# Finer-grained layer norms, with the x1 transposes, modulation and router logits pipelined by 512-column quarter, and the output stored in quarters

A Trainium2 kernel in raw Bass, reviewed for correctness before it was run.

## The reference

~~~python
import math
import jax, jax.numpy as jnp
from jax import lax
import numpy as np
D_MODEL = 2048
BATCH = 1
SEQ = 256
DEPTH = 1
N_ATT_HEADS = 8
HEAD_DIM = 128
ATT_WIDTH = N_ATT_HEADS * HEAD_DIM
DILATED_PATTERNS = ((128, 1), (512, 4), (2048, 16))
ATT_BLOCK = 128
N_SGU_GROUPS = 8
SGU_WIDTH = 1024
SGU_GROUP_DIM = SGU_WIDTH // N_SGU_GROUPS
SGU_CHUNK = 128
N_BRANCHES = 2
BRANCH_WIDTH = 1024
IN_COLS = 3 * ATT_WIDTH + 2 * SGU_WIDTH + N_BRANCHES * D_MODEL
N_REL_BUCKETS = 32
REL_MAX_DISTANCE = 2048
N_EXPERTS = 16
N_EXPERT_GROUPS = 4
EXPERTS_PER_GROUP = N_EXPERTS // N_EXPERT_GROUPS
TOP_K = 2
D_EXPERT = 1024
DEEPNORM_ALPHA = (2 * DEPTH) ** 0.25
DEEPNORM_BETA = (8 * DEPTH) ** -0.25
LN_EPS = 1e-5
N_MOD = 6
kernel_name = "hybrid_dilated_sgu_grouped_moe_deepnorm"
def layer_norm(x, g, b):
    xf = x.astype(jnp.float32)
    mu = xf.mean(-1, keepdims=True)
    var = jnp.mean(jnp.square(xf - mu), -1, keepdims=True)
    return ((xf - mu) * lax.rsqrt(var + LN_EPS)).astype(x.dtype) * g + b
def t5_causal_bucket(dist):
    max_exact = N_REL_BUCKETS // 2
    d_f = jnp.maximum(dist, 1).astype(jnp.float32)
    large = max_exact + (jnp.log(d_f / max_exact) / math.log(REL_MAX_DISTANCE / max_exact)
                         * (N_REL_BUCKETS - max_exact)).astype(jnp.int32)
    large = jnp.minimum(large, N_REL_BUCKETS - 1)
    return jnp.where(dist < max_exact, dist, large)
def dilated_window_attention(q, k, v, rel_bias, window, dilation):
    B, S, H, E = q.shape
    L = S // dilation
    span = window // dilation
    nb = -(-L // ATT_BLOCK)
    Lp = nb * ATT_BLOCK
    def to_classes(t):
        t = t.reshape(B, L, dilation, H, E).transpose(0, 2, 1, 3, 4)
        return jnp.pad(t, ((0, 0), (0, 0), (0, Lp - L), (0, 0), (0, 0)))
    qc, kc, vc = to_classes(q), to_classes(k), to_classes(v)
    qb = qc.reshape(B, dilation, nb, ATT_BLOCK, H, E)
    def windows(t):
        tp = jnp.pad(t, ((0, 0), (0, 0), (ATT_BLOCK, 0), (0, 0), (0, 0)))
        tp = tp.reshape(B, dilation, nb + 1, ATT_BLOCK, H, E)
        return jnp.concatenate([tp[:, :, :-1], tp[:, :, 1:]], axis=3)
    kw, vw = windows(kc), windows(vc)
    q_loc = jnp.arange(ATT_BLOCK)[:, None]
    k_loc = jnp.arange(2 * ATT_BLOCK)[None, :]
    delta = q_loc + ATT_BLOCK - k_loc
    band = (delta >= 0) & (delta <= span)
    bucket = t5_causal_bucket(jnp.maximum(delta, 0) * dilation)
    bias = jnp.transpose(rel_bias[bucket], (2, 0, 1)).astype(jnp.float32)
    k_abs = (jnp.arange(nb)[:, None] - 1) * ATT_BLOCK + k_loc
    mask = band[None] & (k_abs >= 0)[:, None, :]
    s = jnp.einsum('brnqhe,brnkhe->brnhqk', qb, kw).astype(jnp.float32) * (E ** -0.5) + bias
    s = jnp.where(mask[:, None], s, -jnp.inf)
    m = s.max(-1, keepdims=True)
    p = jnp.exp(s - m)
    denom = p.sum(-1, keepdims=True)
    o = jnp.einsum('brnhqk,brnkhe->brnqhe', (p / denom).astype(v.dtype), vw)
    lse = (m + jnp.log(denom))[..., 0]
    o = o.reshape(B, dilation, Lp, H, E)[:, :, :L].transpose(0, 2, 1, 3, 4).reshape(B, S, H, E)
    lse = lse.transpose(0, 1, 2, 4, 3).reshape(B, dilation, Lp, H)[:, :, :L]
    lse = lse.transpose(0, 2, 1, 3).reshape(B, S, H)
    return o, lse
def dilated_mixture(q, k, v, rel_bias):
    outs, lses = [], []
    for window, dilation in DILATED_PATTERNS:
        o, lse = dilated_window_attention(q, k, v, rel_bias, window, dilation)
        outs.append(o)
        lses.append(lse)
    wts = jax.nn.softmax(jnp.stack(lses, 0), axis=0)
    o = jnp.einsum('pbsh,pbshe->bshe', wts, jnp.stack(outs, 0).astype(jnp.float32))
    return o.astype(q.dtype)
def spatial_gating(z, ln_g, ln_b, w_s, b_s):
    B, S, _ = z.shape
    z = jax.nn.gelu(z)
    u, v = jnp.split(z, 2, axis=-1)
    nc = S // SGU_CHUNK
    v = v.reshape(B, nc, SGU_CHUNK, N_SGU_GROUPS, SGU_GROUP_DIM)
    v = layer_norm(v, ln_g.reshape(N_SGU_GROUPS, SGU_GROUP_DIM), ln_b.reshape(N_SGU_GROUPS, SGU_GROUP_DIM))
    causal = jnp.tril(jnp.ones((SGU_CHUNK, SGU_CHUNK), dtype=bool))
    w = jnp.where(causal[None], w_s, 0).astype(v.dtype)
    mixed = jnp.einsum('gts,bnsge->bntge', w, v) + b_s.T[:, :, None]
    return u * mixed.reshape(B, S, SGU_WIDTH)
def grouped_moe(h, router_w, router_b, w_gate, w_up, w_down):
    B, S, D = h.shape
    t = h.reshape(-1, D)
    logits = (t @ router_w).astype(jnp.float32) + router_b
    aff = jax.nn.softmax(logits, axis=-1)
    aff_g = aff.reshape(-1, N_EXPERT_GROUPS, EXPERTS_PER_GROUP)
    group_score = lax.top_k(aff_g, TOP_K)[0].sum(-1)
    best_group = jnp.argmax(group_score, axis=-1)
    in_group = jax.nn.one_hot(best_group, N_EXPERT_GROUPS, dtype=jnp.bool_)[:, :, None]
    masked = jnp.where(in_group, aff_g, -1.0).reshape(-1, N_EXPERTS)
    top_val, top_idx = lax.top_k(masked, TOP_K)
    top_w = top_val / top_val.sum(-1, keepdims=True)
    combine = jnp.sum(jax.nn.one_hot(top_idx, N_EXPERTS, dtype=jnp.float32) * top_w[..., None], axis=1)
    combine = combine.astype(t.dtype)
    y = jnp.zeros_like(t)
    for e in range(N_EXPERTS):
        hid = jax.nn.silu(t @ w_gate[e]) * (t @ w_up[e])
        y = y + combine[:, e:e + 1] * (hid @ w_down[e])
    return y.reshape(B, S, D)
def setup_inputs(seed: int = 0) -> dict:
    key = jax.random.key(seed)
    ks = jax.random.split(key, 24)
    nrm = lambda k, shape, s: jax.random.normal(k, shape, jnp.float32) * s
    D, L = D_MODEL, DEPTH
    return {
        'x': nrm(ks[0], (BATCH, SEQ, D), 1.0),
        'c': nrm(ks[1], (BATCH, D), 1.0),
        'rel_bias': nrm(ks[2], (N_REL_BUCKETS, N_ATT_HEADS), 0.5),
        'router_w': nrm(ks[3], (D, N_EXPERTS), D ** -0.5),
        'router_b': nrm(ks[4], (N_EXPERTS,), 0.01),
        'ada_w': nrm(ks[5], (L, D, N_MOD * D), D ** -0.5),
        'ada_b': nrm(ks[6], (L, N_MOD * D), 0.02),
        'w_in': nrm(ks[7], (L, D, IN_COLS), D ** -0.5),
        'sgu_ln_g': 1.0 + nrm(ks[8], (L, SGU_WIDTH), 0.02),
        'sgu_ln_b': nrm(ks[9], (L, SGU_WIDTH), 0.02),
        'sgu_w': nrm(ks[10], (L, N_SGU_GROUPS, SGU_CHUNK, SGU_CHUNK), SGU_CHUNK ** -0.5),
        'sgu_b': 1.0 + nrm(ks[11], (L, N_SGU_GROUPS, SGU_CHUNK), 0.02),
        'w_branch': nrm(ks[12], (L, N_BRANCHES, BRANCH_WIDTH, D), BRANCH_WIDTH ** -0.5),
        'w_out': nrm(ks[13], (L, D, D), DEEPNORM_BETA * D ** -0.5),
        'ln1_g': 1.0 + nrm(ks[14], (L, D), 0.02),
        'ln1_b': nrm(ks[15], (L, D), 0.02),
        'ln2_g': 1.0 + nrm(ks[16], (L, D), 0.02),
        'ln2_b': nrm(ks[17], (L, D), 0.02),
        'exp_w_gate': nrm(ks[18], (L, N_EXPERTS, D, D_EXPERT), D ** -0.5),
        'exp_w_up': nrm(ks[19], (L, N_EXPERTS, D, D_EXPERT), D ** -0.5),
        'exp_w_down': nrm(ks[20], (L, N_EXPERTS, D_EXPERT, D), DEEPNORM_BETA * D_EXPERT ** -0.5),
    }
def reference(x, c, rel_bias, router_w, router_b, ada_w, ada_b, w_in, sgu_ln_g, sgu_ln_b,
              sgu_w, sgu_b, w_branch, w_out, ln1_g, ln1_b, ln2_g, ln2_b,
              exp_w_gate, exp_w_up, exp_w_down):
    B, S, D = x.shape
    cond = jax.nn.silu(c)
    for l in range(DEPTH):
        mod = cond @ ada_w[l] + ada_b[l]
        sh1, sc1, g1, sh2, sc2, g2 = jnp.split(mod[:, None, :], N_MOD, axis=-1)
        xm = x * (1 + sc1) + sh1
        proj = xm @ w_in[l]
        q, k, v, z, gate_logits = jnp.split(
            proj, [ATT_WIDTH, 2 * ATT_WIDTH, 3 * ATT_WIDTH, 3 * ATT_WIDTH + 2 * SGU_WIDTH], axis=-1)
        hs = (B, S, N_ATT_HEADS, HEAD_DIM)
        y_att = dilated_mixture(q.reshape(hs), k.reshape(hs), v.reshape(hs), rel_bias)
        y_att = y_att.reshape(B, S, ATT_WIDTH)
        y_sgu = spatial_gating(z, sgu_ln_g[l], sgu_ln_b[l], sgu_w[l], sgu_b[l])
        branches = jnp.einsum('bspw,pwd->bspd', jnp.stack([y_att, y_sgu], axis=2), w_branch[l])
        gates = jax.nn.sigmoid(gate_logits.reshape(B, S, N_BRANCHES, D))
        mix = jnp.sum(gates * branches, axis=2) @ w_out[l]
        x = layer_norm(DEEPNORM_ALPHA * x + g1 * mix, ln1_g[l], ln1_b[l])
        hm = x * (1 + sc2) + sh2
        f = grouped_moe(hm, router_w, router_b, exp_w_gate[l], exp_w_up[l], exp_w_down[l])
        x = layer_norm(DEEPNORM_ALPHA * x + g2 * f, ln2_g[l], ln2_b[l])
    return x
_drawn_inputs = setup_inputs
def setup_inputs(seed=0):
    import zlib
    import numpy as np
    out = dict(_drawn_inputs(seed))
    spreads = {}
    factors = {'router_b': 8.0,
     'sgu_ln_g': 3.626,
     'sgu_ln_b': 8.0,
     'sgu_b': 3.578,
     'ln2_g': 2.903,
     'ln2_b': 2.827}
    for name, (base, spread) in spreads.items():
        noise = np.random.default_rng([zlib.crc32(name.encode()), seed]).standard_normal(out[name].shape)
        drawn = base * np.exp(spread * noise) if base else spread * noise
        out[name] = __import__('jax').numpy.asarray(drawn.astype(out[name].dtype))
    for name, factor in factors.items():
        out[name] = (out[name] * factor).astype(out[name].dtype)
    return out
~~~

## The kernel before

This version passed the check below.

Parts that the change does not touch are left out, as marked.

~~~python
from contextlib import ExitStack
import concourse.bass as bass
from concourse import mybir
F32 = mybir.dt.float32
I32 = mybir.dt.int32
ALU = mybir.AluOpType
ACT = mybir.ActivationFunctionType
AX_X = mybir.AxisListType.X
P = 128
D = 2048
T = 256
TT = T // P
KC = D // P
H = 8
G = 8
MOD = 6
NE = 16
NG = 4
F = 1024
PATTERNS = ((128, 1), (512, 4), (2048, 16))
BUCKETS = 32
ALPHA = 2.0 ** 0.25
EPS = 1e-5
QSCALE = float(P) ** -0.5
UW = 512
RING = 3
SLOT = KC * UW
CAP = 64
EXTRA = {1: (64, 32, 2), 2: (96, 32, 3), 3: (128, 64, 4), 4: (192, 64, 7)}
LEVELS = ((1,), (2,), (3, 4))
GRP = 4
TOE = 384
FAR = 1024.0
W_UNITS = ([("v", 0), ("v", 1), ("z", 0), ("q", 0), ("q", 1), ("k", 0), ("k", 1), ("u", 0), ("u", 1), ("z", 1)]
           + [(kind, j) for j in range(4) for kind in ("gate0", "gate1", "branch")]
           + [("out", j) for j in range(4)])
IN_COL = {"q": 0, "k": 1024, "v": 2048, "u": 3072, "z": 4096, "gate0": 5120, "gate1": 7168}
SH1, SC1, G1, SH2, SC2, G2 = range(MOD)
ADA_UNITS = [(m, j) for j in range(4) for m in (SC1, SH1)] + [(m, j) for m in (G1, SC2, SH2, G2) for j in range(4)]
ADA_FIRST = 8
BY_ROWS = 3
STREAM = []
# ... lines 43 to 48 left out
AT = {u: n for n, u in enumerate(STREAM)}
NFRONT = len(STREAM)
NW = len(W_UNITS)
E_UNITS = 6
JOBS = [(i, m) for i, (kind, _) in enumerate(W_UNITS) for m in range(4 if kind == "branch" else 2)]
JOB = {im: n for n, im in enumerate(JOBS)}
# ... lines 55 to 60 left out
SCHEDULE = []
ADA_ROWS = {(1, 0): range(0, 6), (1, 1): range(6, 12), (0, 0): range(12, KC)}
# ... lines 63 to 93 left out
BANK_JOBS = 4 + 4 * GRP
def program(nc, x_tok_d, x_T_d, c_T_d, rel_bias_d, router_w_d, router_b_d, ada_w_d, ada_b_d, w_in_d,
            sgu_g_d, sgu_b_d, sgu_wT_d, sgu_bias_d, w_branch_d, w_out_d, ln1_g_d, ln1_b_d, ln2_g_d, ln2_b_d,
            w_gate_d, w_up_d, w_down_d, square_d, slots_d, buckets_d, out_d):
    with ExitStack() as ctx:
        def sb(name, cols, dt=F32, parts=P):
            return ctx.enter_context(nc.sbuf_tensor(name, [parts, cols], dt))
        def sem(name):
            return ctx.enter_context(nc.semaphore(name))
# ... lines 103 to 129 left out
        psum = [ctx.enter_context(nc.psum_tensor(f"bank{i}", [P, 512], F32)) for i in range(8)]
# ... lines 131 to 200 left out
        toe_dram = nc.dram_tensor("toe_dram", (H, P, TOE), F32, kind="Internal")
# ... lines 202 to 301 left out
        def _(sp):
            sp.dma_start(cT[:, :], c_T_d).then_inc(s_c, 16)
            for n, (kind, i) in enumerate(STREAM):
                if n >= RING and kind != "rows":
                    unit_used(sp, n - RING)
                if kind == "rows":
                    for part, (dst, kind, width) in enumerate(zip(row_parts(n), ("v", "z"), (2 * UW, UW))):
                        if i > 0:
                            sp.wait_ge(rows_used, 2 * (i - 1) + part + 1)
                        rows = w_in_d[i * UW:(i + 1) * UW, IN_COL[kind]:IN_COL[kind] + width]
                        sp.dma_start(dst, rows.rearrange("(k p) n -> p k n", p=P)).then_inc(loaded[n % RING], 16)
                    continue
                if kind == "ada":
# ... lines 315 to 323 left out
                for h in range(2):
                    rows = src[h * 1024:(h + 1) * 1024, col:col + UW].rearrange("(k p) n -> p k n", p=P)
                    sp.dma_start(dst[:, 8 * h:8 * h + 8, :], rows).then_inc(loaded[n % RING], 16)
            def load_unit(g, t):
                e, s = g * GRP + t // E_UNITS, t % E_UNITS
                n = NFRONT + t
                for h in range(2):
# ... lines 331 to 334 left out
                    else:
                        q = s - 4
                        dst = slot(n).rearrange("p (k n) -> p k n", k=8)[:, 4 * h:4 * h + 4, :]
                        src = w_down_d[bass.ds(e, 1), h * 512:(h + 1) * 512, q * 1024:(q + 1) * 1024]
                    sp.dma_start(dst, src.rearrange("o (k p) n -> p (o k) n", p=P)).then_inc(loaded[n % RING], 16)
            def unit_multiplied(g, t):
                ne, s = g * GRP + t // E_UNITS, t % E_UNITS
                done = (used_ac, h_full, used_ac, h_full, y_full, y_full)[s]
                sp.wait_ge(done, ne * 2 + (1, 1, 2, 2, 1, 2)[s])
                sp.sem_inc(slot_freed, 1)
            for t in range(RING):
                unit_used(sp, NFRONT + t - RING)
                load_unit(0, t)
            units = GRP * E_UNITS
            with sp.Fori(0, NE // GRP - 1) as g:
                for t in range(units):
                    unit_multiplied(g, t)
                    load_unit(g, t + RING)
            for t in range(units - RING):
                unit_multiplied(NE // GRP - 1, t)
                load_unit(NE // GRP - 1, t + RING)
            unit_multiplied(NE // GRP - 1, units - RING)
            sp.dma_start(ln2g, ln2_g_d.to_broadcast([P, D])).then_inc(s_ln2, 16)
            sp.dma_start(ln2b, ln2_b_d.to_broadcast([P, D])).then_inc(s_ln2, 16)
            for a in range(TT):
                sp.wait_ge(out_ready, a + 1)
                sp.dma_start(out_d[a * P:(a + 1) * P, :], acc[:, a, :]).then_inc(s_out, 16)
            sp.wait_ge(s_out, 16 * TT)
        @block.gpsimd
        def _(pool):
            pool.memset(eps[:, :], EPS).then_inc(s_ones, 1)
            pool.memset(ones[:, :], 1.0).then_inc(s_ones, 1)
            pool.memset(cond_pad[:, :], 0.0).then_inc(s_pad, 1)
            pool.wait_ge(s_sguw, 16)
            w3 = sgu_wT[:, :].rearrange("p (g t) -> p g t", g=G)
            pool.affine_select(out=w3, in_=w3, compare_op=ALU.is_ge, fill=0.0, base=0,
                               pattern=[[0, G], [1, P]], channel_multiplier=-1).then_inc(causal, 1)
        def sum_bank(x, a, c):
            spare = psum[4] if x == 4 else psum[EXTRA[x][2]]
            four = (psum[6], psum[7], psum[5], spare)
            if strips(x) == 4:
                if a is None:
                    return four[c][:, :].rearrange("p (a n) -> p a n", a=TT)
                return four[c][:, a * 256:(a + 1) * 256]
            return four[2 * a + c][:, :]
        def joined(eng, name, count, extra, total):
            def level(n):
                xs = LEVELS[n]
                with eng.If(count > EXTRA[xs[0]][0]):
# ... lines 384 to 398 left out
        def expert_pe(pe, mm, g, le, count):
# ... lines 400 to 402 left out
            def gate_up(x, j, half):
                w = slot(NFRONT + le * E_UNITS + 2 * j + half).rearrange("p (k u n) -> p k u n", k=8, u=2)
                n, m = P // strips(x), 512 // strips(x)
                for k in range(8):
                    for c in range(strips(x)):
                        last = nc.tensor.matmul(bank_of(x, j)[n * c:n * c + n, 0:2 * m], tokens(x, 8 * half + k),
                                                w[:, k, :, m * c:m * c + m],
                                                start=(half == 0 and k == 0), stop=(half == 1 and k == 7),
                                                tile_position=(0, n * c), skip_group_check=True)
                return last
            def down(x, q, ks):
                w = slot(NFRONT + le * E_UNITS + 4 + q).rearrange("p (k n) -> p k n", k=8)
                n, m = P // strips(x), 1024 // strips(x)
                for k in ks:
                    for c in range(strips(x)):
                        last = nc.tensor.matmul(bank_of(x, q)[n * c:n * c + n, 0:m], hidT[x][:, k, :],
                                                w[:, k, m * c:m * c + m], start=(k == 0), stop=(k == 7),
                                                tile_position=(0, n * c), skip_group_check=True)
# ... lines 421 to 429 left out
            def extra(sec):
                def run(x):
                    xp, xa, xd = x_pe[x], x_act[x], x_dve[x]
                    R, C = rounds(x), strips(x)
# ... lines 434 to 538 left out
        def _(pe):
            def mm(out, lhsT, rhs, start, stop):
                return nc.tensor.matmul(out, lhsT, rhs, start=start, stop=stop)
            def ada_step(a):
# ... lines 543 to 572 left out
            for r in range(4):
# ... lines 574 to 580 left out
                if r == 0:
                    pe.wait_ge(s_rel, 32)
                    pe.wait_ge(s_relone, 1)
                    mm(psum[5][0:H, 0:TOE], rel[:, :], buckets, True, True).then_inc(s_toep, 1)
                    pe.wait_ge(s_toer, 1)
                unit_loaded(pe, AT["rows", r])
                pe.wait_ge(xm_ready, r + 1)
                wv, wz = row_parts(AT["rows", r])
                for i in range(BY_ROWS):
                    w = wz if i == 2 else wv[:, :, i * UW:(i + 1) * UW]
                    for m in range(TT):
# ... lines 592 to 596 left out
                        elif m == TT - 1 and i > 0:
                            last.then_inc(rows_used, 1)
            def part(i, m, h):
                kind, j = W_UNITS[i]
                n, job = AT[("w", i)], JOB[i, m]
# ... lines 602 to 612 left out
                if kind == "branch":
                    src = attT if h == 0 else uT
                    for k in range(8):
                        last = mm(bank[:, h * T:(h + 1) * T], w[:, 8 * h + k, m * P:(m + 1) * P], src[:, k, :],
                                  k == 0, k == 7)
                elif kind in ("v", "z", "out"):
                    src = mixT if kind == "out" else xmT
                    for k in range(8 * h, 8 * h + 8):
                        last = mm(bank[:, :], src[:, k, m * P:(m + 1) * P], w[:, k, :], k == 0, k == KC - 1)
                else:
                    c = 2 * m + h
                    for k in range(KC):
                        last = mm(bank[:, h * T:(h + 1) * T], w[:, k, c * P:(c + 1) * P], xmT[:, k, :],
                                  k == 0, k == KC - 1)
                if h == 1:
                    last.then_inc(job_full, 1)
            def att(s):
                if s < H:
                    if s == 0:
                        pe.wait_ge(act_emptied, 14)
                    else:
                        pe.wait_ge(sc_taken, s)
                    mm(psum[4][:, 0:P], qT[:, s, 0:P], kT[:, s, 0:P], True, True)
                    mm(psum[4][:, P:3 * P], qT[:, s, P:T], kT[:, s, :], True, True).then_inc(sc_full, 1)
                if 1 <= s <= H:
                    pe.wait_ge(p_norm, s)
# ... lines 639 to 641 left out
                    for b in range(3):
                        last = nc.tensor.transpose(psum[5][:, b * P:(b + 1) * P], pr[:, b * P:(b + 1) * P], ident)
                    last.then_inc(pt_full, 1)
                if s >= 2:
# ... lines 646 to 648 left out
                        pe.wait_ge(o_taken, h)
                    ptb = pTs[h % 2]
                    mm(psum[6][:, 0:T], v[:, 0, h * P:(h + 1) * P], ptb[:, 0:T], True, False)
                    mm(psum[6][:, P:T], v[:, 1, h * P:(h + 1) * P], ptb[:, T:3 * P], False, True).then_inc(o_full, 1)
            def mix(m):
                a = m // 2
                if m == 0:
                    pe.wait_ge(z_ready, 1)
                    pe.wait_ge(causal, 1)
                    pe.wait_ge(pt_taken, H)
                    pe.wait_ge(o_taken, H)
                    pe.wait_ge(sc_taken, H)
                if m == 3:
                    pe.wait_ge(mix_taken, 1)
                bank = psum[4 + m % 3]
                for q in range(4):
                    grp = 4 * (m % 2) + q
                    out = bank[:, q * P:(q + 1) * P]
                    mm(out, zv[:, a, grp * P:(grp + 1) * P], sgu_wT[:, grp * P:(grp + 1) * P], True, False)
                    last = mm(out, ident[0:G, grp:grp + 1].to_broadcast([G, P]), sgu_bias[:, :], False, True)
                last.then_inc(mix_full, 1)
            for step in SCHEDULE:
                if step[0] == "part":
                    part(*step[1:])
                elif step[0] == "att":
                    att(step[1])
                elif step[0] == "ada":
                    ada_step(step[1])
                elif step[0] == "mix":
                    mix(step[1])
            pe.wait_ge(s_router, 48)
            for a in range(TT):
                pe.wait_ge(x1_ready, a + 1)
                for m in range(4):
                    if a > 0:
                        pe.wait_ge(xt_taken[m % 2], m // 2 + 1)
                    for kk in range(4):
                        k = 4 * m + kk
                        last = nc.tensor.transpose(psum[4 + m][:, kk * P:(kk + 1) * P], x1[:, a, k * P:(k + 1) * P], ident)
                    last.then_inc(xt_full, 1)
                for k in range(KC):
                    if k % 4 == 0:
                        m = k // 4
                        pe.wait_ge(xt_taken[m % 2], 2 * a + m // 2 + 1)
                    last = mm(psum[a][0:NE, 0:P], router_w[:, k * NE:(k + 1) * NE], hmT[:, k, a * P:(a + 1) * P],
                              k == 0, k == KC - 1)
                last.then_inc(lg_full, 1)
            pe.wait_ge(lg_copied, TT)
            for a in range(TT):
                last = nc.tensor.transpose(psum[4][:, a * NE:(a + 1) * NE], lgT[:, a * P:(a + 1) * P], ident[0:NE, 0:NE])
            last.then_inc(lg_turned, 1)
            pe.wait_ge(mask_ready, 1)
            mm(psum[5][:, 0:NE], upper, mask[:, 0:NE], True, True)
            mm(psum[5][:, NE:2 * NE], ones[:, :], mask[:, 0:NE], True, False)
            mm(psum[5][:, NE:2 * NE], upper, mask[:, NE:2 * NE], False, True)
            mm(psum[5][:, 2 * NE:3 * NE], ones[:, :], mask[:, 0:NE], True, False)
            mm(psum[5][:, 2 * NE:3 * NE], ones[:, :], mask[:, NE:2 * NE], False, True).then_inc(place_full, 1)
            pe.wait_ge(routed, 1)
            with pe.Fori(0, NE // GRP) as g:
                pe.wait_ge(hot_ready, g + 1)
                for m in range(KC // 2):
                    b = m % 2
                    pe.wait_ge(m_taken[b], g * BANK_JOBS + m // 2 + 1)
                    for kk in range(2):
                        k = 2 * m + kk
                        for a in range(TT):
                            last = mm(psum[6 + b][:, kk * T:(kk + 1) * T], x1[:, a, k * P:(k + 1) * P],
                                      hot[:, a, :, :].rearrange("p e s -> p (e s)"), a == 0, a == TT - 1)
                    last.then_inc(m_full[b], 1)
                for le in range(GRP):
                    count = pe.value_load(counts[0:1, bass.ds(g * GRP + le, 1)], min_val=0, max_val=T)
                    expert_pe(pe, mm, g, le, count)
        def expert_act(act, g, le, count):
            ne = g * GRP + le
            def take_turned(x, j):
                C = strips(x)
# ... lines 725 to 768 left out
        def _(act):
# ... lines 770 to 828 left out
            def ada_take(a):
# ... lines 830 to 833 left out
                elif m == G2:
                    c, q = j % 2, j // 2
                    half = slice(64 * c, 64 * c + 64)
                    act.activation(g2x[half, q * UW:(q + 1) * UW], psum[7][half, :], ACT.Copy)
                    for i in range(2):
                        strip = slice(64 * c + 32 * i, 64 * c + 32 * i + 32)
                        ins = act.activation(g2n[strip, q * 256:(q + 1) * 256], psum[7][strip, i * 256:(i + 1) * 256],
                                             ACT.Copy)
                else:
                    col = (2 if m == SC2 else 3) * KC + 4 * j
                    ins = act.activation(modcol[:, col:col + 4], psum[7][:, 0:4], ACT.Copy)
                ins.then_inc(ada_outa, 1)
            def att(s):
                if s < H:
                    pr = prob[s % 2]
                    act.wait_ge(s_max, s + 1)
                    act.activation(pr[:, 0:P], pr[:, 0:P], ACT.Exp, bias=nmax2[s % 2][:, 0:1],
                                   accum_out=rsum2[s % 2][:, 0:1])
                    act.activation(pr[:, P:3 * P], pr[:, P:3 * P], ACT.Exp, bias=nmax2[s % 2][:, 1:2],
                                   accum_out=rsum2[s % 2][:, 1:2]).then_inc(s_exp, 1)
                if s >= 2:
                    act.wait_ge(o_full, s - 1)
                    act.activation(attT[:, s - 2, :], psum[6][:, 0:T], ACT.Copy).then_inc(o_taken, 1)
            for i in range(BY_ROWS):
                for m in range(TT):
                    evict(i, m)
            for step in SCHEDULE:
                if step[0] == "part" and step[3] == 1 and not by_dve(JOB[step[1], step[2]]):
                    evict(step[1], step[2])
                elif step[0] == "att":
                    att(step[1])
                elif step[0] == "ada":
                    ada_take(step[1])
                elif step[0] == "norm":
                    act.wait_ge(z_var, 1)
                    act.activation(zrstd, zmv[:, :, 1], ACT.Sqrt, bias=eps[:, :]).then_inc(z_std, 1)
                if step == ("mix", 3):
                    act.wait_ge(sc_taken, H)
                    act.wait_ge(z_ready, 1)
                    load(x1, x_tok_d.rearrange("(a p) d -> p a d", p=P), s_x)
                    act.wait_ge(mix_full, 4)
                    load(ln1g, ln1_g_d.to_broadcast([P, D]), s_ln1)
            act.wait_ge(job_full, JOB[W_UNITS.index(("branch", 3)), 3] + 1)
            load(ln1b, ln1_b_d.to_broadcast([P, D]), s_ln1)
            def roots(first):
                for a in range(TT):
                    act.wait_ge(l_var, first + a + 1)
                    act.activation(lrstd[:, a:a + 1], lmv[:, a, 1:2], ACT.Sqrt, bias=eps[:, :]).then_inc(l_std, 1)
            def modulate(a, m):
                act.wait_ge(xt_full, 4 * a + m + 1)
                for kk in range(4):
                    k = 4 * m + kk
                    ins = act.activation(hmT[:, k, a * P:(a + 1) * P], psum[4 + m][:, kk * P:(kk + 1) * P], ACT.Identity,
                                         scale=modcol[:, 2 * KC + k:2 * KC + k + 1],
                                         bias=modcol[:, 3 * KC + k:3 * KC + k + 1])
                ins.then_inc(xt_taken[0], 1)
            roots(0)
            act.wait_ge(s_sc2, 1)
            for a in range(TT):
                for m in (0, 2):
                    modulate(a, m)
                act.wait_ge(lg_full, a + 1)
                act.activation(lgT[:, a * P:(a + 1) * P], psum[a][0:NE, 0:P], ACT.Copy).then_inc(lg_copied, 1)
            act.wait_ge(lg_sub, 1)
            act.activation(aff, aff, ACT.Exp).then_inc(lg_exp, 1)
            for a in range(TT):
                act.activation(acc[:, a, :], x1[:, a, :], ACT.Copy, scale=ALPHA).then_inc(acc_ready, 1)
            act.wait_ge(routed, 1)
            with act.Fori(0, NE // GRP) as g:
                for m in range(KC // 2):
                    b = m % 2
                    act.wait_ge(m_full[b], g * BANK_JOBS + m // 2 + 1)
                    for kk in range(2):
                        k = 2 * m + kk
                        ins = act.activation(xe[:, k, :], psum[6 + b][:, kk * T:(kk + 1) * T], ACT.Identity,
                                             scale=modcol[:, 2 * KC + k:2 * KC + k + 1],
                                             bias=modcol[:, 3 * KC + k:3 * KC + k + 1])
                    ins.then_inc(m_taken[b], 1)
                for le in range(GRP):
                    count = act.value_load(counts[0:1, bass.ds(g * GRP + le, 1)], min_val=0, max_val=T)
                    expert_act(act, g, le, count)
            roots(TT)
        @block.vector
        def _(dve):
            links = [0]
            def link(ins):
                links[0] += 1
                ins.then_inc(link_dve, 1)
                dve.wait_ge(link_dve, links[0])
            link(dve.memset(rel[BUCKETS:BUCKETS + 1, :], 1.0))
            dve.sem_inc(s_relone, 1)
            dve.wait_ge(s_cond, 1)
            def scaled(x, gamma, beta, a, first, done):
                dve.wait_ge(l_std, first + a + 1)
                link(dve.reciprocal(lrstd[:, a:a + 1], lrstd[:, a:a + 1]))
                link(dve.tensor_scalar(x[:, a, :], x[:, a, :], lmv[:, a, 0:1], lrstd[:, a:a + 1],
                                       ALU.subtract, ALU.mult))
                link(dve.tensor_tensor(x[:, a, :], x[:, a, :], gamma, ALU.mult))
                dve.tensor_tensor(x[:, a, :], x[:, a, :], beta, ALU.add).then_inc(done, 1)
            def ada_take(a):
                m, j = ADA_UNITS[a]
                dve.wait_ge(ada_sum, a + 1)
                dst = modcol[:, (0 if m == SC1 else KC) + 4 * j:(0 if m == SC1 else KC) + 4 * j + 4]
                ins = dve.tensor_scalar(dst, psum[7][:, 0:4], 1.0 if m == SC1 else 0.0, None, ALU.add)
                ins.then_inc(ada_out, 1)
                if m == SH1:
                    dve.wait_ge(ada_out, a + 1)
                    dve.wait_ge(s_xT, 64)
                    for k in range(4 * j, 4 * j + 4):
                        ins = dve.tensor_scalar(xmT[:, k, :], xmT[:, k, :], modcol[:, k:k + 1],
                                                modcol[:, KC + k:KC + k + 1], ALU.mult, ALU.add)
                    ins.then_inc(xm_ready, 1)
            def ada_part(a, ks):
                dst = ada_row[a % 2]
                if ks[0] == 0:
                    unit_loaded(dve, AT["ada", a])
                    if a >= 2:
                        dve.wait_ge(ada_sum, max(a - 1, ADA_FIRST))
                w = slot(AT["ada", a]).rearrange("p (k n) -> p k n", n=UW)
                for k in ks:
                    if k == 0:
                        ins = dve.tensor_scalar(dst, w[:, 0, :], condT[:, 0:1], None, ALU.mult)
                    else:
                        ins = dve.scalar_tensor_tensor(out=dst, in0=w[:, k, :], scalar=condT[:, k:k + 1], in1=dst,
                                                       op0=ALU.mult, op1=ALU.add)
                    if k < KC - 1:
                        link(ins)
# ... lines 961 to 964 left out
            def att(s):
                if s < H:
# ... lines 967 to 972 left out
                    dve.scalar_tensor_tensor(out=pr[:, 0:P], in0=psum[4][:, 0:P], scalar=QSCALE,
                                             in1=toep[:, s, P:T], op0=ALU.mult, op1=ALU.add)
                    ins = dve.scalar_tensor_tensor(out=pr[:, P:3 * P], in0=psum[4][:, P:3 * P], scalar=QSCALE,
                                                   in1=toep[:, s, :], op0=ALU.mult, op1=ALU.add)
                    ins.then_inc(sc_taken, 1)
                    dve.wait_ge(sc_taken, s + 1)
# ... lines 979 to 992 left out
            def gating_norm():
# ... lines 994 to 1013 left out
                for a in range(TT):
                    ins = dve.tensor_tensor(zv[:, a, :], zv[:, a, :], sgu_b, ALU.add)
                ins.then_inc(z_ready, 1)
            def gated(m):
                a, half = m // 2, m % 2
                dve.wait_ge(mix_full, m + 1)
                u = uT[:, 4 * half:4 * half + 4, a * P:(a + 1) * P]
                dve.tensor_tensor(u, u, psum[4 + m % 3][:, :].rearrange("p (q t) -> p q t", q=4), ALU.mult)\
                   .then_inc(mix_taken, 1)
            def evict(i, m):
# ... lines 1024 to 1028 left out
                if kind == "branch":
                    dve.wait_ge(act_emptied, evictions(JOB[i - 1, m // 2]))
                    ins = dve.tensor_tensor(t, bank, gates[:, m, :, :].rearrange("p b t -> p (b t)"), ALU.mult)
                    ins.then_inc(dve_emptied, 1)
                    dve.wait_ge(dve_emptied, evictions(job))
                    dve.tensor_tensor(mixT[:, 4 * j + m, :], t[:, 0:T], t[:, T:2 * T], ALU.add).then_inc(mix_ready, 1)
                else:
                    cols = slice(j * UW, (j + 1) * UW)
                    if j == 0 and m == 0:
                        dve.wait_ge(s_x, 16)
                    dve.tensor_tensor(t, bank, g1b[:, cols], ALU.mult).then_inc(dve_emptied, 1)
                    dve.wait_ge(dve_emptied, evictions(job))
                    link(dve.scalar_tensor_tensor(out=x1[:, m, cols], in0=x1[:, m, cols], scalar=ALPHA, in1=t,
                                                  op0=ALU.mult, op1=ALU.add))
                    ins = dve.bn_stats(lstat[:, m, j, :], x1[:, m, cols])
                    if j == 3:
                        link(ins)
                        if m == 0:
                            dve.wait_ge(s_ln1, 32)
                        dve.bn_aggr(lmv[:, m, :], lstat[:, m, :, :].rearrange("p n s -> p (n s)")).then_inc(l_var, 1)
                        scaled(x1, ln1g, ln1b, m, 0, x1_ready)
            for step in SCHEDULE:
                if step[0] == "part" and step[3] == 1 and by_dve(JOB[step[1], step[2]]):
                    evict(step[1], step[2])
                elif step[0] == "att":
                    att(step[1])
                elif step[0] == "adapart":
                    ada_part(*step[1:])
                elif step[0] == "norm":
                    gating_norm()
                elif step[0] == "mix":
                    gated(step[1])
                elif step == ("ada", len(ADA_UNITS) - 1):
                    dve.wait_ge(ada_outa, len(ADA_UNITS) - ADA_FIRST)
                    dve.tensor_scalar(modcol[:, 2 * KC:3 * KC], modcol[:, 2 * KC:3 * KC], 1.0, None, ALU.add)\
                       .then_inc(s_sc2, 1)
                    dve.memset(cmp_, 0.0)
                    link(dve.memset(gcmp, 0.0))
            def tiles(t, n):
                return t.rearrange("p (a e) -> p a e", e=n)
            for a in range(TT):
                for m in (1, 3):
                    dve.wait_ge(xt_full, 4 * a + m + 1)
                    for kk in range(4):
                        k = 4 * m + kk
                        ins = dve.tensor_scalar(hmT[:, k, a * P:(a + 1) * P], psum[4 + m][:, kk * P:(kk + 1) * P],
                                                modcol[:, 2 * KC + k:2 * KC + k + 1],
                                                modcol[:, 3 * KC + k:3 * KC + k + 1], ALU.mult, ALU.add)
                    ins.then_inc(xt_taken[1], 1)
            dve.wait_ge(s_router, 48)
            dve.wait_ge(lg_turned, 1)
            lg = psum[4][:, 0:2 * NE]
            link(dve.tensor_tensor(tiles(aff, NE), tiles(lg, NE),
                                   router_b.rearrange("p (a e) -> p a e", a=1).to_broadcast([P, TT, NE]), ALU.add))
            link(dve.tensor_reduce(gsc[:, 0:TT], tiles(aff, NE), AX_X, ALU.max))
            for a in range(TT):
                ins = dve.tensor_scalar(aff[:, a * NE:(a + 1) * NE], aff[:, a * NE:(a + 1) * NE], gsc[:, a:a + 1],
                                        None, ALU.subtract)
            ins.then_inc(lg_sub, 1)
            dve.wait_ge(lg_exp, 1)
            link(dve.tensor_reduce(gsc[:, 0:TT], tiles(aff, NE), AX_X, ALU.add))
            link(dve.reciprocal(gsc[:, 2:2 + TT], gsc[:, 0:TT]))
            for a in range(TT):
                ins = dve.tensor_scalar(aff[:, a * NE:(a + 1) * NE], aff[:, a * NE:(a + 1) * NE],
                                        gsc[:, 2 + a:3 + a], None, ALU.mult)
            link(ins)
            def ranks(out, val, buf, n):
                val = val.rearrange("p (n j) -> p n j", j=4)
                c = buf.rearrange("p (n i j) -> p n i j", i=4, j=4)
                for i in range(4):
# ... lines 1099 to 1105 left out
                link(dve.tensor_reduce(out.rearrange("p (n j) -> p n j", j=4), c.rearrange("p n i j -> p n j i"),
                                       AX_X, ALU.add))
            ranks(rank, aff, cmp_, TT * NG)
            link(dve.tensor_scalar(sel, rank, 1.5, None, ALU.is_lt))
            link(dve.tensor_tensor(best, sel, aff, ALU.mult))
            link(dve.tensor_reduce(gsc, best.rearrange("p (n j) -> p n j", j=4), AX_X, ALU.add))
            ranks(grank, gsc, gcmp, TT)
            link(dve.tensor_scalar(grank, grank, 0.5, None, ALU.is_lt))
            in_best = grank.rearrange("p (n o) -> p n o", o=1).to_broadcast([P, TT * NG, 4])
            dve.tensor_tensor(mask.rearrange("p (n j) -> p n j", j=4), sel.rearrange("p (n j) -> p n j", j=4),
                              in_best, ALU.mult).then_inc(mask_ready, 1)
            link(dve.tensor_tensor(best.rearrange("p (n j) -> p n j", j=4), best.rearrange("p (n j) -> p n j", j=4),
                                   in_best, ALU.mult))
            link(dve.tensor_reduce(gsc[:, 0:TT], tiles(best, NE), AX_X, ALU.add))
            link(dve.reciprocal(gsc[:, 2:2 + TT], gsc[:, 0:TT]))
            for a in range(TT):
                ins = dve.tensor_scalar(wts[:, a * NE:(a + 1) * NE], best[:, a * NE:(a + 1) * NE],
                                        gsc[:, 2 + a:3 + a], None, ALU.mult)
            link(ins)
            dve.wait_ge(place_full, 1)
            link(dve.scalar_tensor_tensor(out=place, in0=psum[5][:, 0:2 * NE], scalar=-FAR, in1=mask,
                                          op0=ALU.add, op1=ALU.mult))
            link(dve.tensor_scalar(place, place, FAR, None, ALU.add))
            dve.tensor_copy(counts[:, :], psum[5][:, 2 * NE:3 * NE]).then_inc(routed, 1)
            dve.wait_ge(routed, 1)
# ... lines 1131 to 1134 left out
            dve.sem_inc(t_taken, 1)
            def slot_no(first, n, copies):
                return slots[:, first:first + n].rearrange("p (o s) -> p o s", o=1).to_broadcast([P, copies, n])
            with dve.Fori(0, NE // GRP) as g:
# ... lines 1139 to 1147 left out
                for le in range(GRP):
# ... lines 1149 to 1155 left out
                    def extra(sec):
                        def run(x):
                            xp, xa, xd = x_pe[x], x_act[x], x_dve[x]
                            R, C = rounds(x), strips(x)
# ... lines 1160 to 1165 left out
                            if sec == "A":
# ... lines 1167 to 1173 left out
                                for q in range(R):
# ... lines 1175 to 1181 left out
                                    dve.tensor_tensor(dst, own[:, :].rearrange("p (i c s) -> p i c s", i=4, c=C),
                                                      col(2), ALU.mult).then_inc(xd, 1)
                                    dve.wait_ge(xd, ne * dve_count(x, "all") + 2 * q + 2)
                                    ins = dve.tensor_tensor(dst, dst, col(3), ALU.add)
# ... lines 1186 to 1188 left out
                            elif sec in "BD":
                                event = "h0" if sec == "B" else "h1"
                                dve.wait_ge(xa, ne * act_count(x, "all") + act_count(x, event))
                                m = 512 // C
                                dve.tensor_tensor(hidx[x], hidx[x], own[:, m:2 * m], ALU.mult).then_inc(xd, 1)
                                dve.wait_ge(xd, d(event))
                            else:
# ... lines 1196 to 1198 left out
                                dve.wait_ge(xp, p("y1" if q else "y0"))
                                dve.tensor_tensor(passing[:, 0:m], own[:, 0:m], gate, ALU.mult).then_inc(xd, 1)
                                dve.wait_ge(xp, p("all" if q else "s0"))
                                dst = acc[:, :, q * 1024:(q + 1) * 1024].rearrange("p a (c n) -> p a c n", c=C)
# ... lines 1203 to 1214 left out
                    def extras(sec):
                        joined(dve, "dve", count, extra(sec),
                               (lambda x: dve.sem_inc(x_dve[x], dve_count(x, "all"))) if sec == "F" else None)
                    def add(bank, q, a, c):
                        dst = acc[:, a, q * 1024 + c * 512:q * 1024 + (c + 1) * 512]
                        return dve.tensor_tensor(dst, bank[:, :], dst, ALU.add)
# ... lines 1221 to 1225 left out
                    for j, (one, two) in enumerate((("B", "C"), ("D", "E"))):
                        extras(one)
                        dve.wait_ge(h_silu, ne * 2 + 1 + j)
                        dve.tensor_tensor(hid[j], silu_g[j], psum[j][:, 256:512], ALU.mult).then_inc(hid_ready, 1)
                        if two == "E":
                            extras(two)
# ... lines 1232 to 1234 left out
                    for q in range(2):
                        for a in range(TT):
                            for c in range(2):
                                dve.wait_ge(m_full[c], g * BANK_JOBS + 4 * (le + 1) + 2 * q + a + 1)
                                add(psum[6 + c], q, a, c).then_inc(m_taken[c], 1)
                    for c in range(2):
                        dve.wait_ge(m_taken[c], g * BANK_JOBS + 4 * (le + 2) + 1)
            dve.wait_ge(s_ln2, 32)
            for a in range(TT):
                for q in range(4):
                    ins = dve.bn_stats(lstat[:, a, q, :], acc[:, a, q * 512:(q + 1) * 512])
                link(ins)
                dve.bn_aggr(lmv[:, a, :], lstat[:, a, :, :].rearrange("p n s -> p (n s)")).then_inc(l_var, 1)
            for a in range(TT):
                scaled(acc, ln2g, ln2b, a, TT, out_ready)
_OUT = (1, T, D)
def kernel(**inputs):
# ... lines 1252 to 1293 left out
    args = {k + "_d": nc.dram_tensor("in_" + k, t.shape, F32, kind="ExternalInput").ap() for k, t in arrays.items()}
    out = nc.dram_tensor("out", (T, D), F32, kind="ExternalOutput").ap()
# ... lines 1296 to 1299 left out
~~~

## The change

Both layer norms now work on 512-column quarters with two fused vector instructions per quarter. The centring of the first quarter starts before the standard deviation is back, and each finished quarter is announced separately. PE transposes the first token tile's early quarters before its last half of the output projection. ACT takes nearly all of the modulation, so router logits for tile 0 can proceed while DVE finishes tile 1, and the result leaves in eight smaller DMAs.

~~~diff
--- before.py
+++ after.py
@@ -356,11 +356,13 @@
             unit_multiplied(NE // GRP - 1, units - RING)
             sp.dma_start(ln2g, ln2_g_d.to_broadcast([P, D])).then_inc(s_ln2, 16)
             sp.dma_start(ln2b, ln2_b_d.to_broadcast([P, D])).then_inc(s_ln2, 16)
             for a in range(TT):
-                sp.wait_ge(out_ready, a + 1)
-                sp.dma_start(out_d[a * P:(a + 1) * P, :], acc[:, a, :]).then_inc(s_out, 16)
-            sp.wait_ge(s_out, 16 * TT)
+                for q in range(4):
+                    cols = slice(q * 512, (q + 1) * 512)
+                    sp.wait_ge(out_ready, 4 * a + q + 1)
+                    sp.dma_start(out_d[a * P:(a + 1) * P, cols], acc[:, a, cols]).then_inc(s_out, 16)
+            sp.wait_ge(s_out, 16 * 4 * TT)
         @block.gpsimd
         def _(pool):
             pool.memset(eps[:, :], EPS).then_inc(s_ones, 1)
             pool.memset(ones[:, :], 1.0).then_inc(s_ones, 1)
@@ -666,34 +668,48 @@
                     out = bank[:, q * P:(q + 1) * P]
                     mm(out, zv[:, a, grp * P:(grp + 1) * P], sgu_wT[:, grp * P:(grp + 1) * P], True, False)
                     last = mm(out, ident[0:G, grp:grp + 1].to_broadcast([G, P]), sgu_bias[:, :], False, True)
                 last.then_inc(mix_full, 1)
+            def turn_x1(a, m):
+                pe.wait_ge(x1_ready, 4 * a + m + 1)
+                if a > 0:
+                    pe.wait_ge(xt_taken[0], m + 1)
+                for kk in range(4):
+                    k = 4 * m + kk
+                    last = nc.tensor.transpose(psum[4 + m][:, kk * P:(kk + 1) * P], x1[:, a, k * P:(k + 1) * P], ident)
+                last.then_inc(xt_full, 1)
+            def logits(a, m):
+                if (a, m) == (1, 3):
+                    pe.wait_ge(xt_taken[1], 1)
+                else:
+                    pe.wait_ge(xt_taken[0], 4 * a + m + 1)
+                for k in range(4 * m, 4 * m + 4):
+                    last = mm(psum[a][0:NE, 0:P], router_w[:, k * NE:(k + 1) * NE], hmT[:, k, a * P:(a + 1) * P],
+                              k == 0, k == KC - 1)
+                if m == 3:
+                    last.then_inc(lg_full, 1)
             for step in SCHEDULE:
+                if step == ("part", NW - 1, 1, 1):
+                    for m in range(3):
+                        turn_x1(0, m)
                 if step[0] == "part":
                     part(*step[1:])
                 elif step[0] == "att":
                     att(step[1])
                 elif step[0] == "ada":
                     ada_step(step[1])
                 elif step[0] == "mix":
                     mix(step[1])
+            turn_x1(0, 3)
             pe.wait_ge(s_router, 48)
-            for a in range(TT):
-                pe.wait_ge(x1_ready, a + 1)
-                for m in range(4):
-                    if a > 0:
-                        pe.wait_ge(xt_taken[m % 2], m // 2 + 1)
-                    for kk in range(4):
-                        k = 4 * m + kk
-                        last = nc.tensor.transpose(psum[4 + m][:, kk * P:(kk + 1) * P], x1[:, a, k * P:(k + 1) * P], ident)
-                    last.then_inc(xt_full, 1)
-                for k in range(KC):
-                    if k % 4 == 0:
-                        m = k // 4
-                        pe.wait_ge(xt_taken[m % 2], 2 * a + m // 2 + 1)
-                    last = mm(psum[a][0:NE, 0:P], router_w[:, k * NE:(k + 1) * NE], hmT[:, k, a * P:(a + 1) * P],
-                              k == 0, k == KC - 1)
-                last.then_inc(lg_full, 1)
+            for m in range(4):
+                logits(0, m)
+            for m in range(3):
+                turn_x1(1, m)
+            logits(1, 0)
+            turn_x1(1, 3)
+            for m in range(1, 4):
+                logits(1, m)
             pe.wait_ge(lg_copied, TT)
             for a in range(TT):
                 last = nc.tensor.transpose(psum[4][:, a * NE:(a + 1) * NE], lgT[:, a * P:(a + 1) * P], ident[0:NE, 0:NE])
             last.then_inc(lg_turned, 1)
@@ -874,27 +890,31 @@
                     act.wait_ge(mix_full, 4)
                     load(ln1g, ln1_g_d.to_broadcast([P, D]), s_ln1)
             act.wait_ge(job_full, JOB[W_UNITS.index(("branch", 3)), 3] + 1)
             load(ln1b, ln1_b_d.to_broadcast([P, D]), s_ln1)
-            def roots(first):
-                for a in range(TT):
-                    act.wait_ge(l_var, first + a + 1)
-                    act.activation(lrstd[:, a:a + 1], lmv[:, a, 1:2], ACT.Sqrt, bias=eps[:, :]).then_inc(l_std, 1)
+            def root(first, a):
+                act.wait_ge(l_var, first + a + 1)
+                act.activation(lrstd[:, a:a + 1], lmv[:, a, 1:2], ACT.Sqrt, bias=eps[:, :]).then_inc(l_std, 1)
             def modulate(a, m):
                 act.wait_ge(xt_full, 4 * a + m + 1)
                 for kk in range(4):
                     k = 4 * m + kk
                     ins = act.activation(hmT[:, k, a * P:(a + 1) * P], psum[4 + m][:, kk * P:(kk + 1) * P], ACT.Identity,
                                          scale=modcol[:, 2 * KC + k:2 * KC + k + 1],
                                          bias=modcol[:, 3 * KC + k:3 * KC + k + 1])
                 ins.then_inc(xt_taken[0], 1)
-            roots(0)
-            act.wait_ge(s_sc2, 1)
-            for a in range(TT):
-                for m in (0, 2):
-                    modulate(a, m)
+            def copy_logits(a):
                 act.wait_ge(lg_full, a + 1)
                 act.activation(lgT[:, a * P:(a + 1) * P], psum[a][0:NE, 0:P], ACT.Copy).then_inc(lg_copied, 1)
+            root(0, 0)
+            act.wait_ge(s_sc2, 1)
+            for m in range(4):
+                modulate(0, m)
+            root(0, 1)
+            copy_logits(0)
+            for m in range(3):
+                modulate(1, m)
+            copy_logits(1)
             act.wait_ge(lg_sub, 1)
             act.activation(aff, aff, ACT.Exp).then_inc(lg_exp, 1)
             for a in range(TT):
                 act.activation(acc[:, a, :], x1[:, a, :], ACT.Copy, scale=ALPHA).then_inc(acc_ready, 1)
@@ -911,9 +931,10 @@
                     ins.then_inc(m_taken[b], 1)
                 for le in range(GRP):
                     count = act.value_load(counts[0:1, bass.ds(g * GRP + le, 1)], min_val=0, max_val=T)
                     expert_act(act, g, le, count)
-            roots(TT)
+            for a in range(TT):
+                root(TT, a)
         @block.vector
         def _(dve):
             links = [0]
             def link(ins):
@@ -923,14 +944,24 @@
             link(dve.memset(rel[BUCKETS:BUCKETS + 1, :], 1.0))
             dve.sem_inc(s_relone, 1)
             dve.wait_ge(s_cond, 1)
             def scaled(x, gamma, beta, a, first, done):
+                def columns(t, q):
+                    return t[..., q * 512:(q + 1) * 512]
+                def centred(q):
+                    part = columns(x[:, a, :], q)
+                    return dve.scalar_tensor_tensor(out=part, in0=part, scalar=lmv[:, a, 0:1], in1=columns(gamma, q),
+                                                    op0=ALU.subtract, op1=ALU.mult)
+                dve.wait_ge(l_var, first + a + 1)
+                centred(0)
                 dve.wait_ge(l_std, first + a + 1)
                 link(dve.reciprocal(lrstd[:, a:a + 1], lrstd[:, a:a + 1]))
-                link(dve.tensor_scalar(x[:, a, :], x[:, a, :], lmv[:, a, 0:1], lrstd[:, a:a + 1],
-                                       ALU.subtract, ALU.mult))
-                link(dve.tensor_tensor(x[:, a, :], x[:, a, :], gamma, ALU.mult))
-                dve.tensor_tensor(x[:, a, :], x[:, a, :], beta, ALU.add).then_inc(done, 1)
+                for q in range(4):
+                    part = columns(x[:, a, :], q)
+                    dve.scalar_tensor_tensor(out=part, in0=part, scalar=lrstd[:, a:a + 1], in1=columns(beta, q),
+                                             op0=ALU.mult, op1=ALU.add).then_inc(done, 1)
+                    if q < 3:
+                        link(centred(q + 1))
             def ada_take(a):
                 m, j = ADA_UNITS[a]
                 dve.wait_ge(ada_sum, a + 1)
                 dst = modcol[:, (0 if m == SC1 else KC) + 4 * j:(0 if m == SC1 else KC) + 4 * j + 4]
@@ -1065,17 +1096,15 @@
                     dve.memset(cmp_, 0.0)
                     link(dve.memset(gcmp, 0.0))
             def tiles(t, n):
                 return t.rearrange("p (a e) -> p a e", e=n)
-            for a in range(TT):
-                for m in (1, 3):
-                    dve.wait_ge(xt_full, 4 * a + m + 1)
-                    for kk in range(4):
-                        k = 4 * m + kk
-                        ins = dve.tensor_scalar(hmT[:, k, a * P:(a + 1) * P], psum[4 + m][:, kk * P:(kk + 1) * P],
-                                                modcol[:, 2 * KC + k:2 * KC + k + 1],
-                                                modcol[:, 3 * KC + k:3 * KC + k + 1], ALU.mult, ALU.add)
-                    ins.then_inc(xt_taken[1], 1)
+            dve.wait_ge(xt_full, 4 * TT)
+            for kk in range(4):
+                k = KC - 4 + kk
+                ins = dve.tensor_scalar(hmT[:, k, P:T], psum[7][:, kk * P:(kk + 1) * P],
+                                        modcol[:, 2 * KC + k:2 * KC + k + 1],
+                                        modcol[:, 3 * KC + k:3 * KC + k + 1], ALU.mult, ALU.add)
+            ins.then_inc(xt_taken[1], 1)
             dve.wait_ge(s_router, 48)
             dve.wait_ge(lg_turned, 1)
             lg = psum[4][:, 0:2 * NE]
             link(dve.tensor_tensor(tiles(aff, NE), tiles(lg, NE),
~~~

## The check

The check is the build for the chip, then a run in the instruction-level simulator with its race detector on. The run must end, and the outputs must be finite and agree with the reference within bounds. The ways it can end:

A. it passes
B. a data race: two accesses to the same memory (SBUF, PSUM or DRAM) that nothing orders, a PSUM bank conflict among them
C. a semaphore race: a wait that different increments can meet, or an increment or clear that is not ordered with a wait and can change what the wait sees
D. deadlock or hang: instructions wait on each other for ever, whether the build finds the cycle, the simulator stops, or the run times out
E. NaN or inf turns up in an output or on the way
F. wrong values: finite, but they differ from the reference by more than the check allows
G. a read of memory that was never written or still holds another tile's data, or an access out of bounds
H. the build refuses the kernel: no space, an operand or instruction that the hardware rules do not allow, or a check of the builder such as low-precision accumulation
I. the chip stops the program with an error

## The review, before the run

**Layer norm on DVE.** `centred(0)` reads `lmv` after `dve.wait_ge(l_var, first + a + 1)`. `bn_aggr` gives l_var 1 and 2 in the first norm, and 3 and 4 in the second (`first` = TT). `centred(0)` has no link of its own, but the linked `reciprocal` follows it on the same in-order engine. The passing code already relies on that, with several instructions and `link(ins)` only on the last. For q = 1 to 3, `link(centred(q + 1))` covers the read. The Trainium skill's VectorE page says a same-engine read-after-write needs such a wait; each one here has it. The algebra is ((x−mu)·gamma)·rstd + beta, equal up to rounding.

**x1_ready.** It now counts 8. `turn_x1(a, m)` waits for 4a+m+1, which is exactly the quarter holding chunks 4m to 4m+3. Later `centred` writes touch other columns.

**xt_full and xt_taken.**
- PE issues the turns in order (0,0) to (0,3), then (1,0) to (1,3), so xt_full reaches 8.
- ACT waits for 1 to 7 and DVE for 8.
- `xt_taken[0]` is raised by ACT alone, 4 times for tile 0 and 3 for tile 1. `turn_x1(1, m)` needs m+1 and `logits(1, m)` needs 5, 6, 7.
- `logits(1, 3)` uses `xt_taken[1]`, raised once by DVE. Each semaphore has one raising engine.

**Cycles.**
- Before part (25,1,1), PE waits for x1_ready 1 to 3. That needs job 58, its DVE eviction and ACT's `root(0, 0)`, none of which needs job 59 directly.
- `modulate(0, 3)` needs `turn_x1(0, 3)`, which needs only x1_ready 4.
- `root(0, 1)` needs job 59, which PE has issued by then.
- `copy_logits(0)` precedes `modulate(1, 0)`, and `logits(0, 3)` needs no tile 1 work.
- A cycle would appear if the last "ada" step stood after the last part. ACT finishes its schedule before `root(0, 0)`, and `s_sc2` now precedes `root(0, 1)`. The `ADA_ROWS` keys finish a unit at (0,0). An early place is very likely.

**PSUM.**
- Early transposes write banks 4 to 6. Their last readers are DVE's `gated` (before x1_ready in DVE order) and ACT's attention copies (ordered by `o_taken`).
- Bank 7 is written after the schedule, behind x1_ready 4 and so behind ACT's ada reads.
- Job 59's group is open across the transposes. The PSUM page of the Trainium skill confines a first-matmul clear to its own bank. The old code wrote banks 4 to 7 without waiting for job 59's eviction, so job 59 lies in 0 to 3.
- `logits(0, ·)` into `psum[0]` no longer waits for DVE's later evictions. JOBS has 60 entries, and a four-bank rotation puts job 59 in bank 3 (or bank 1 if counted from job 6). Bank 0's last job is then evicted before x1_ready.
- `psum[4]` is reused for `lgT` behind `lg_copied` = 2, after ACT's last modulate.

**Least trusted place.** `modulate(0, m)` now writes `hmT` while PE may still read `mixT` for job 59 and DVE may still read `g1b` and its temporary. Before, `roots(0)` waited for l_var 2 first. If the `hmT` columns of tile 0 shared bytes with the `mixT` columns that job 59 reads, this would be a race. The allocation is not shown. `xmT` is the natural partner: it has the same shape and is dead after the gates. `ln1g` and `ln1b` were already exposed to this overlap in the passing version.

**Output.** Eight DMAs give s_out 128, matching `16 * 4 * TT`. Each waits for its own quarter, and acc is not rewritten there.

**Build.** `t[..., …]` on an access pattern is a new idiom, a small risk. Start partitions agree and in-place `scalar_tensor_tensor` is already used.

**Numerics.** Only last-bit changes reach the router; a flipped choice is improbable.

Chances: A 0.79, B 0.08, C 0.01, D 0.05, E 0.005, F 0.02, G 0.01, H 0.03, I 0.005.

Forecast: A

## The result

The version passed the check.

## Which parts matter

Each of these was run through the same check:

- the change without its part at lines 360 to 362 (from `sp.wait_ge(out_ready, a + 1)`) of the kernel before: failed with a data race ("RaceCondition: Single-core race (core 0) / READ(region_a) without proper synchronization with prior op WRITE(region_a) which is DVE instruction #862, but this READ is only synchronized with DVE instructions through #861. The current op is SDMA packets on HWDGE queue of SP (qSPDynamicHW) engines 0,1,2,3,4,5,6,7,8,9,10,11,12,13,14,15 (#297 on engine 0). / Prior Instruction I-11663 : DVE TensorScalarPtr out=[dt.float32@region_a_set+512:[[4096, 128], [1, 512]]] in=[dt.float32@region_a_set+512:[[4096, 128], [1, 512]], dt.float32@small_set+208:[[640, 128], [1,")
- the change without its part at lines 927 to 1077 (from `dve.wait_ge(l_std, first + a + 1)`) of the kernel before: deadlocked ("DeadlockException: Deadlock detected! / simulate(): machine quiescent with 64 timeline(s) still parked — deadlock: /   core 0 I-11700: parked on SemWait { wait: SyncWait { sync_type: semaphore, id: 96, ant_name: Some("barrier_Pool_Activation_PE_DVE_SP_gather"), wait_mode: sem_ge_imm, wait_value: Some(4), wait_reg: None }, receive_overhead_ns: 8 }")

## Why

The change holds because every new per-quarter increment has a consumer that waits for the matching quarter. The early PE work also depends on nothing that PE has yet to issue.

**Quarter counts on the output.** `scaled` raises `done` in a loop of four, so `out_ready` runs from 1 to 8. SP waits for `4 * a + q + 1` and copies only `acc[:, a, cols]`. The run that kept the old store decides this place. There SP waited for 1, which now means only the first quarter of tile 0, and copied the whole row. The detector reported a READ of `region_a` unordered with DVE instruction #862, whose output is `region_a_set+512` with 512 columns. That fits quarter 1 being centred just after quarter 0 was announced at #861. The final wait of `16 * 4 * TT` is 128, which equals eight DMAs of 16.

**Quarter counts into PE.** PE waits at `4 * a + m + 1` before it transposes chunks 4m to 4m+3, exactly the quarter that increment covers. The run without the changes at lines 927 to 1077 kept the old `scaled` and the old DVE modulation loop, and it deadlocked. In code order, PE stands in front of `("part", NW - 1, 1, 1)`. `turn_x1(0, 0)` passes on 1, then `turn_x1(0, 1)` waits for `x1_ready` 2. The old `scaled` raises one count per tile. The second count needs tile 1's statistics, hence the output-projection job whose last half PE issues only after this wait. So PE waits for DVE, and DVE waits for PE. The message names only a barrier wait at instruction I-11700, so this cycle comes from the code. Both pieces were reverted together, so the run does not test the DVE modulation loop alone.

**No cycle in the shipped order.** The three early turns need `x1_ready` 1 to 3, all from tile 0. ACT runs `root(0, 0)`, the `s_sc2` wait, four `modulate(0, m)`, then `root(0, 1)`. The last of those modulations needs `xt_full` 4, which tile 0's `turn_x1(0, 3)` supplies. Moving `root(0, 1)` behind `modulate(1, 0)` would close a cycle. `modulate(1, 0)` needs `xt_full` 5, that needs `x1_ready` 5, and that needs `l_std` 2 from the moved root (not run).

**Transpose hand-back.** `xt_taken[0]` gets 4 + 3 = 7 counts from ACT, and `xt_taken[1]` gets 1 from DVE. `turn_x1(1, m)` needs at most 4. `logits(1, m)` needs 5, 6 and 7, and its last quarter uses `pe.wait_ge(xt_taken[1], 1)`. Without that special case it would wait for an eighth count that nobody raises (not run).

**The schedule match.** If `step == ("part", NW - 1, 1, 1)` never matched, three turns would be missing. `turn_x1(0, 3)` alone would raise `xt_full` to 1. ACT would then stop in `modulate(0, 1)`, waiting for 2, and PE in `logits(0, 1)`, waiting for `xt_taken[0]` 2, so the kernel would hang (not run). The pass shows that it matches.

**Inside the norm.** `centred(0)` runs behind the `l_var` wait and is covered by the linked `reciprocal` after it. Later quarters use `link(centred(q + 1))`. Each quarter's final write and the next quarter's centring touch different columns. The formula differs from the old one only in the order of the multiplications.

**Not settled.** The allocation of `hmT`, the bank of the last job and the full schedule are left out. The pass says the detector found no conflict there. It does not say whether disjoint memory or ordering prevents one.

## On a chip

The check gives no speed: the DMA page of the Trainium skill puts a roughly fixed 2 µs on each DMA, so whether eight stores of 256 KiB gain over two of 1 MiB is open. Whether the chip's own rounding could move a router choice near a tie is also open, and nothing shown measures it.

## The review in hindsight

The forecast of a pass was right. The deciding steps were the matching of `x1_ready` 4a+m+1 to the quarter PE reads, the count of 4 + 3 on `xt_taken[0]` with 1 on `xt_taken[1]`, and the check that PE's early wait needs only job 58. The two partial runs fail at the places where those counts meet: the store and `scaled`.

There are real gaps. The review took for granted that the schedule contains the tuple `("part", NW - 1, 1, 1)` and did not say what a mismatch would do, though the hang with `xt_full` at 1 could be worked out from printed code. It placed job 59 in bank 3 or 1 by assuming a four-bank rotation. Its distrust of `hmT` sharing bytes with `mixT` was reasonable: ACT really does start modulating earlier. The pass reported no such race, but the layout remains unseen. The output paragraph was right that each store waits for its own quarter, and the run with the old store shows that this wait is needed.

## What to carry to other kernels

When a producer starts announcing quarters instead of whole tiles, recount every consumer of that semaphore. An old wait value still passes but now covers less data, and the run that kept the old store raced for this reason. The reverse mismatch hangs: a consumer expecting quarter counts from a producer that still gives one per tile waits for ever, which by the code is how the other partial run ended. When an engine's wait is moved ahead of its own later work, follow each count it needs back to its source and check that none of it needs that later work.
